# A change to a kernel

A Trainium2 kernel in raw Bass. Each change is traced through the code before it is run; then its result is given, and at the end why.

## The inputs

From the reference program:

~~~python
D_MODEL = 1024
BATCH = 1
SEQ = 256
DEPTH = 1
HEAD_DIM = 64
A_Q_HEADS = D_MODEL // HEAD_DIM
A_KV_HEADS = A_Q_HEADS // 4
A_HALF_WINDOW = 128
B_GROUPS = ((128, 1), (512, 4), (2048, 16))
B_HEADS_PER_GROUP = 4
B_N_HEADS = B_HEADS_PER_GROUP * len(B_GROUPS)
TOTAL_BIAS_HEADS = A_Q_HEADS + B_N_HEADS
N_BUCKETS = 32
MAX_DISTANCE = 1024
N_EXPERTS = 32
TOP_K = 4
D_FF = D_MODEL
SWIGLU_LIMIT = 7.0
SWIGLU_ALPHA = 1.702
EPS = 1e-5
NEG_INF = -1e30
A_Q_W = A_Q_HEADS * HEAD_DIM
A_KV_W = A_KV_HEADS * HEAD_DIM
B_QKV_W = B_N_HEADS * HEAD_DIM
B_OUT_W = B_HEADS_PER_GROUP * HEAD_DIM
IN_WIDTHS = (A_Q_W, A_KV_W, A_KV_W, B_QKV_W, B_QKV_W, B_QKV_W, D_MODEL, D_MODEL)
IN_WIDTH = sum(IN_WIDTHS)
kernel_name = "hybrid_gated_window_dilated_attn_moe"
_drawn_inputs = setup_inputs
def setup_inputs(seed: int = 0) -> dict:
    key = jax.random.key(seed)
    ks = jax.random.split(key, 20)
    nrm = jax.random.normal
    f32 = jnp.float32
    Ly = DEPTH
    return {
        "x": nrm(ks[0], (BATCH, SEQ, D_MODEL), f32),
        "norm_mix": 1.0 + 0.02 * nrm(ks[1], (Ly, D_MODEL), f32),
        "w_in": nrm(ks[2], (Ly, D_MODEL, IN_WIDTH), f32) * D_MODEL ** -0.5,
        "b_in": 0.02 * nrm(ks[3], (Ly, IN_WIDTH), f32),
        "sinks": 0.5 * nrm(ks[4], (Ly, A_Q_HEADS), f32),
        "rel_bias": 0.2 * nrm(ks[5], (N_BUCKETS, TOTAL_BIAS_HEADS), f32),
        "w_branch_a": nrm(ks[6], (Ly, A_Q_W, D_MODEL), f32) * A_Q_W ** -0.5,
        "w_branch_b": nrm(ks[7], (Ly, B_OUT_W, D_MODEL), f32) * B_OUT_W ** -0.5,
        "w_out": nrm(ks[8], (Ly, D_MODEL, D_MODEL), f32) * D_MODEL ** -0.5,
        "norm_ffn": 1.0 + 0.02 * nrm(ks[9], (Ly, D_MODEL), f32),
        "router_w": nrm(ks[10], (Ly, D_MODEL, N_EXPERTS), f32) * D_MODEL ** -0.5,
        "router_b": 0.01 * nrm(ks[11], (Ly, N_EXPERTS), f32),
        "w_gate": nrm(ks[12], (Ly, N_EXPERTS, D_MODEL, D_FF), f32) * D_MODEL ** -0.5,
        "b_gate": 0.01 * nrm(ks[13], (Ly, N_EXPERTS, D_FF), f32),
        "w_up": nrm(ks[14], (Ly, N_EXPERTS, D_MODEL, D_FF), f32) * D_MODEL ** -0.5,
        "b_up": 0.01 * nrm(ks[15], (Ly, N_EXPERTS, D_FF), f32),
        "w_down": nrm(ks[16], (Ly, N_EXPERTS, D_FF, D_MODEL), f32) * D_FF ** -0.5,
        "b_down": 0.01 * nrm(ks[17], (Ly, N_EXPERTS, D_MODEL), f32),
        "norm_final": 1.0 + 0.02 * nrm(ks[18], (D_MODEL,), f32),
    }
def setup_inputs(seed=0):
    import zlib
    import numpy as np
    out = dict(_drawn_inputs(seed))
    spreads = {}
    factors = {'sinks': 64.0,
     'b_gate': 25.131,
     'b_up': 36.86,
     'b_down': 24.117,
     'norm_final': 24.43,
     'norm_mix': 2.826,
     'router_b': 4.802}
    for name, (base, spread) in spreads.items():
        noise = np.random.default_rng([zlib.crc32(name.encode()), seed]).standard_normal(out[name].shape)
        drawn = base * np.exp(spread * noise) if base else spread * noise
        out[name] = __import__('jax').numpy.asarray(drawn.astype(out[name].dtype))
    for name, factor in factors.items():
        out[name] = (out[name] * factor).astype(out[name].dtype)
    return out
~~~

## The kernel

This version passes the check below. Parts that the changes do not touch are left out, as marked.

~~~python
from contextlib import ExitStack
import numpy as np
import concourse.bass as bass
from concourse import mybir
F32 = mybir.dt.float32
F32R = mybir.dt.float32r
I32 = mybir.dt.int32
ALU = mybir.AluOpType
ACT = mybir.ActivationFunctionType
AX = mybir.AxisListType
P = 128
BANK = 512
S, D = 256, 1024
TT = S // P
KC = D // P
DH = 64
QA, KVA = 16, 4
HB, NG = 4, 3
DILATION = (1, 4, 16)
B_HALF = 64
A_HALF = 128
NU = QA + HB * NG
BUCKETS, MAX_DISTANCE = 32, 1024
E, TOPK = 32, 4
CAP = 64
PASSES = S // CAP
FAR = 1000.0
LIMIT, ALPHA, EPS, NEG = 7.0, 1.702, 1e-5, -1e30
SCALE = DH ** -0.5
T_QA, T_KA, T_VA, T_QB, T_KB, T_VB, T_GA, T_GB, T_END = np.cumsum(
    [0, QA * DH, KVA * DH, KVA * DH, HB * NG * DH, HB * NG * DH, HB * NG * DH, D, D]) // P
IN_WIDTH = int(T_END) * P
SLOT = 2 * D
PIECE = SLOT // KC
_QA, _KA, _VA, _QB, _KB, _VB, _GA, _GB, _WB = (int(t) * P // PIECE for t in (
    T_QA, T_KA, T_VA, T_QB, T_KB, T_VB, T_GA, T_GB, T_END))
ORDER = [*range(_QB, _GA), *range(_KA, _QB), *range(_QA, _KA), *range(_GA, _WB)]
Q_B, K_B, V_B, K_A, V_A, Q_A, GATE_A, GATE_B, W_B = *(ORDER.index(p) for p in (_QB, _KB, _VB, _KA, _VA, _QA, _GA, _GB)), _WB
W_A = W_B + 1
W_OUT = W_A + D // PIECE
N_PIECES = W_OUT + D // PIECE
RAW, SPLIT = 3, 3
ROWS = 4
PARTS = KC // ROWS
LOADS = 3 * PARTS
RING = 40 // ROWS
PASS_LOADS = E * LOADS
PAIRS = E // 2
TURN_EXPERTS = 10
TURN_LOADS = TURN_EXPERTS * LOADS
HEAD = 2
TURNS = (E - HEAD) // TURN_EXPERTS
LAST_TWO = [(E - 2, j) for j in range(2 * PARTS)] + [(E - 1, j) for j in range(2 * PARTS)] + [
    (e, j) for e in (E - 2, E - 1) for j in range(2 * PARTS, LOADS)]
assert TURN_LOADS % RING == 0 and HEAD + TURNS * TURN_EXPERTS == E and RING <= HEAD * LOADS
def t5_buckets(rel):
    half = BUCKETS // 2
    exact = half // 2
    n = np.abs(rel)
    large = exact + (np.log(np.maximum(n, 1) / exact) / np.log(MAX_DISTANCE / exact) * (half - exact)).astype(np.int32)
    return (np.where(rel > 0, half, 0) + np.where(n < exact, n, np.minimum(large, half - 1))).astype(np.int32)
def constants():
    square = np.zeros((P, 4 * P), np.float32)
# ... lines 64 to 74 left out
def build(nc, io, out, scratch):
    def chunk(k):
        return slice(k * P, (k + 1) * P)
    def in_order(o):
        return o.rearrange("p (i c) -> p i c", c=ROWS)
    def by_chunk(o):
        return o.rearrange("p (c i) -> p i c", c=ROWS)
    def rows_of(k):
        return slice(k // ROWS * ROWS * P + k % ROWS, (k // ROWS + 1) * ROWS * P, ROWS)
    B_PAIRS = 2 * NG
    N_PAIRS = B_PAIRS + QA // 2
    FIRST_SLOT = K_A
    MIXED = 2 + QA // 2
    def heads_of(w):
        return QA + w % NG * HB + w // NG * 2 if w < B_PAIRS else 2 * (w - B_PAIRS)
    def tile_of(w):
        return w % NG * 2 + w // NG if w < B_PAIRS else w - B_PAIRS
    def mixed_by(j):
        return NG * (j + 1) if j < 2 else B_PAIRS + j - 1
    def mixed_chunk(j):
        return KC + j if j < 2 else j - 2
    N_GATE = W_B - GATE_A
    ctx = ExitStack()
    def sem(name):
        return ctx.enter_context(nc.semaphore(name))
    def area(at):
        here = [at]
        def place(name, shape, dt=F32):
            t = nc.alloc_sbuf_tensor_at(name, shape, dt, offset=here[0])
            here[0] += -(-int(np.prod(shape[1:])) * 4 // 32) * 32
            return t
        return place, here
    with ctx:
        psum = ctx.enter_context(nc.psum_tensor("psum", [P, 8 * BANK], F32))
        def bank(i, n=1):
            return psum[:, i * BANK:(i + n) * BANK]
# ... lines 111 to 134 left out
        PROBS = 4
# ... lines 136 to 142 left out
        ident, tri, ones, slots = (square[:, i, :] for i in range(4))
# ... lines 144 to 159 left out
        rank = place("rank", [P, TT, PASSES * E + 2])
# ... lines 161 to 164 left out
        weights = place("weights", [P, TT, E])
# ... lines 166 to 170 left out
        hidden_ahead = place("hidden_ahead", [P, KC, CAP])
# ... lines 172 to 196 left out
        gu = nc.alloc_sbuf_tensor_at("gu", [P, D], F32, offset=at_down_bias - D * 4)
# ... lines 198 to 209 left out
        gate_c, hidden = guT[:, :, 0, :], guT[:, :, 1, :]
# ... lines 211 to 215 left out
        y_half = place("y_half", [P, BANK])
        spreadT = place("spreadT", [P, S])
        spread = place("spread", [P, TT, 2 * CAP])
# ... lines 219 to 221 left out
        def raw_place(p):
            return (p - (N_PIECES - RAW)) % RAW
        def split_place(p):
            return p % SPLIT
# ... lines 226 to 229 left out
        slot = [nc.alloc_sbuf_tensor_at(f"slot{i}", [P, ROWS, D], F32, offset=at) for i, at in enumerate(at_slot)]
# ... lines 231 to 239 left out
        sumsq_done, vec, x2_up = sem("sumsq_done"), sem("vec"), sem("x2_up")
# ... lines 241 to 266 left out
        used = sem("used")
        first_used, early_in = sem("first_used"), sem("early_in")
        xT_half, gu_half = sem("xT_half"), sem("gu_half")
        gather_half = sem("gather_half")
        pick_done, spread_done, gather_up, xT_done, spreadT_up, spreadT_done = (sem(n) for n in (
            "pick_done", "spread_done", "gather_up", "xT_done", "spreadT_up", "spreadT_done"))
        gu_left, gu_right, guT_up, guT_done, gate_done, sig_done, up_done, gated_done, hidden_done, y_copied = (
            sem(n) for n in ("gu_left", "gu_right", "guT_up", "guT_done", "gate_done", "sig_done", "up_done",
                             "gated_done", "hidden_done", "y_copied"))
        y_up, result_done, y_out = sem("y_up"), sem("result_done"), sem("y_out")
        block = ctx.enter_context(nc.Block())
        def is_value(p):
            return V_B <= p < K_A or p == V_A
        def n_values(p):
            return sum(is_value(i) for i in range(p))
        def split(p):
            return (lo_done, p) if p else (first_lo, 1)
        def place_of(n):
            return n % RING, n // RING
        def arrivals(i):
            return len(range(i, PASS_LOADS - 1, RING))
        def last_before(n):
            return max(range(n, PASS_LOADS, RING))
        PROJ, SCORE, TURN, PV = (0, 1), (2, 3), (4, 5), (6, 7)
        BRANCH_B, BRANCH_A = (2, 3, 1, 0), (2, 3)
        GU_BIAS, COLUMNS, TABLE = 4, 6, 7
        TABLE_PIECE = 2
        GU, GATHER, DOWN, Y = 0, 2, 3, 4
        LOGITS, RANKS, COUNT = (0, 1), (0, 2), 1
        def window(w, i, iq):
            return windows[:, w % 2, i, iq * P:iq * P + S]
        def mixed(j):
            return (mixB_hi[:, j, :], mixB_lo[:, j, :]) if j < 2 else (mixA_hi[:, j - 2, :], mixA_lo[:, j - 2, :])
        def mix_bank(j):
            return bank(PV[j % 2])[:, 0:S]
        @block.sync
        def _(sp):
# ... lines 304 to 336 left out
            def load(n, e, j=None):
                j = n % LOADS if j is None else j
                h, w = (j // 2, weights_of[j % 2]) if j < 2 * PARTS else (j - 2 * PARTS, weights_of[2])
                src = w[e, h] if isinstance(e, int) else w[bass.ds(e, 1), h].rearrange("o p n -> (o p) n")
                i, _ = place_of(n)
                sp.dma_start(slot[i][:, :, :].rearrange("p c n -> p (c n)"), src).then_inc(slot_in[i], 16)
# ... lines 343 to 362 left out
            def load_half(n, half, arrived):
                c = slice(half * ROWS // 2, (half + 1) * ROWS // 2)
                sp.dma_start(slot[n % RING][:, c, :], weights_of[2][n // LOADS, n % LOADS - 2 * PARTS].rearrange(
                    "p (c n) -> p c n", c=ROWS)[:, c, :]).then_inc(arrived, 16)
            def load_tenth(i):
                for n in range(i * RING // 10, (i + 1) * RING // 10):
                    load(n, n // LOADS)
# ... lines 370 to 393 left out
            load_tenth(8)
            sp.wait_ge(x2_up, TT)
            load_tenth(9)
            sp.wait_ge(sumsq_done, TT + 1)
            sp.dma_start(down_bias[:, :], io["b_down"][0]).then_inc(down_bias_in, 16)
            sp.wait_ge(first_used, 1)
            for n in range(RING, RING + 2):
                load_half(n, 0, early_in)
            sp.wait_ge(used, 2)
            for n in range(RING, RING + 2):
                load_half(n, 1, slot_in[n % RING])
            for n in range(RING + 2, HEAD * LOADS):
                sp.wait_ge(used, n - RING + 1)
                load(n, n // LOADS)
            with sp.Fori(0, TURNS - 1) as i:
# ... lines 409 to 412 left out
            with sp.If(n > 0):
                with sp.Fori(1, n + 1) as p:
                    for m in range(HEAD * LOADS):
                        if m < RING:
                            sp.wait_ge(used, p * PASS_LOADS + (last_before(m) + 1 - PASS_LOADS))
                        else:
                            sp.wait_ge(used, p * PASS_LOADS + (m - RING + 1))
                        load(m, m // LOADS)
                    with sp.Fori(0, TURNS - 1) as i:
                        load_turn(p * PASS_LOADS, i)
                    load_turn(p * PASS_LOADS, TURNS - 1, final=True)
            sp.wait_ge(used, n * PASS_LOADS + (PASS_LOADS - LOADS))
            sp.dma_start(gain_final, io["norm_final"].unsqueeze(0).to_broadcast([P, D])).then_inc(gain_in, 16)
            for tt in range(TT):
# ... lines 427 to 430 left out
        def _(pool):
            pool.wait_ge(first_hi, 1)
            nc.gpsimd.tensor_tensor(piece_lo[:, 0, :], raw[:, raw_place(0), :], piece_hi[:, 0, :].bitcast(F32),
                                    ALU.subtract).then_inc(first_lo, 1)
            pool.wait_ge(table_out, 16)
            for w in range(N_PAIRS):
                if w >= 2:
                    pool.wait_ge(logits_done, w - 1)
                src = bass.AP(scratch.tensor, heads_of(w) * 2 * S, [[1, P], [2 * S, 2], [1, 3 * P]])
                pool.dma_start(windows[:, w % 2, :, :], src).then_inc(window_in[w % 2], 16)
            pool.wait_ge(x2_up, TT)
            nc.gpsimd.memset(y_half[:, :], 0.0).then_inc(y_copied, 1)
            nc.gpsimd.memset(spreadT[:, :], 0.0).then_inc(spreadT_done, 1)
        @block.scalar
        def _(act):
            squared = [0]
            def root_of_sum(at):
                squared[0] += 1
                act.wait_ge(sumsq_done, squared[0])
                nc.scalar.activation(stats[:, at:at + 1], stats[:, at:at + 1], ACT.Sqrt, bias=eps[:, :],
                                     scale=1.0 / D).then_inc(root_done, 1)
            def split_hi(p):
                if p >= N_PIECES:
                    return
                act.wait_ge(raw_in[p % RAW], 16 * (p // RAW + 1))
                if p >= SPLIT:
                    act.wait_ge(piece_up, p - SPLIT + 1)
                nc.scalar.copy(piece_hi[:, p % SPLIT, :], raw[:, raw_place(p), :]).then_inc(hi_done, 1)
            def load_table(i, function):
                nc.scalar.activation(unused[:, i:i + 1], one[:, :], function)
# ... lines 461 to 512 left out
            def copy_turned(w):
                if w >= 2:
                    act.wait_ge(weighed, w - 1)
                for i in range(2):
                    act.wait_ge(turned_up, 2 * w + i + 1)
                    nc.scalar.copy(probsT[:, w % 2, i].rearrange("p a b -> p (a b)"),
                                   bank(TURN[i])).then_inc(turned_copied, 1)
            def mix_hi(j):
                act.wait_ge(weighed, mixed_by(j))
                nc.scalar.copy(mixed(j)[0][:, ::-1], mix_bank(j)).then_inc(mix_hi_done, 1)
            def mixes_after(w):
                return [j for j in range(MIXED) if mixed_by(j) == w + 1]
            def gate(i):
                v = gates[:, i].rearrange("p f s -> p (f s)")
                nc.scalar.activation(v, v, ACT.Sigmoid).then_inc(gates_done, 1)
# ... lines 528 to 570 left out
            for tt in range(TT):
                act.wait_ge(x2_up, tt + 1)
                nc.scalar.copy(by_chunk(h2[:, tt, 0:BANK]), in_order(bank(Y + 2 * tt))).then_inc(h2_left, 1)
                act.wait_ge(h2_left, tt + 1)
                act.wait_ge(h2_right, tt + 1)
                nc.scalar.activation(squares[tt][:, :], h2[:, tt, :], ACT.Square,
                                     accum_out=stats[:, 8 + tt:9 + tt]).then_inc(sumsq_done, 1)
                act.wait_ge(h2T_up, 2 * tt + 1)
                nc.scalar.copy(h2T[tt][:, 0:KC // 2, :], bank(2 * tt).rearrange("p (c s) -> p c s", s=P)).then_inc(h2T_left, 1)
                root_of_sum(8 + tt)
            for tt in range(TT):
# ... lines 582 to 584 left out
            def copy_gathered(pair):
                for k in range(KC):
                    if k == 0:
                        act.wait_ge(gather_half, pair + 1)
                    if k == KC // 2:
                        act.wait_ge(gather_up, pair + 1)
                    at = k % (KC // 2) * 2 * CAP
                    last = nc.scalar.activation(xT[:, k, :], bank(DOWN if k < KC // 2 else GATHER)[:, at:at + 2 * CAP],
                                                ACT.Copy, scale=gain_ffn[:, k:k + 1])
                    if k == KC // 2 - 1:
                        last.then_inc(xT_half, 1)
                last.then_inc(xT_done, 1)
            copy_gathered(0)
            act.wait_ge(passes_done, 1)
            n_passes = act.value_load(further[0:1, 0:1], min_val=0, max_val=PASSES - 1) + 1
            load_table(2, ACT.Sigmoid)
            with act.Fori(0, n_passes) as p:
# ... lines 602 to 605 left out
                def copy_left(it):
                    act.wait_ge(gu_half, it + 1)
                    nc.scalar.copy(by_chunk(gu[:, 0:BANK]), in_order(bank(GU))).then_inc(gu_left, 1)
                def sigmoids(it):
                    for half in range(2):
                        f = slice(half * KC // 2, (half + 1) * KC // 2)
                        act.wait_ge(gate_done, 2 * it + half + 1)
                        nc.scalar.activation(sig[:, f, :], gate_c[:, f, :], ACT.Sigmoid, scale=ALPHA).then_inc(sig_done, 1)
                with act.Fori(0, PAIRS - 1) as t:
                    for odd in range(2):
# ... lines 616 to 618 left out
                        if odd:
                            act.wait_ge(used, it * LOADS + 2 * PARTS)
                            copy_gathered(pair + 1)
                        sigmoids(it)
                        act.wait_ge(used, (it + 1) * LOADS)
                        nc.scalar.copy(y_half[:, :], bank(DOWN)).then_inc(y_copied, 1)
                pair = p * PAIRS + (PAIRS - 1)
                it = pair * 2
                copy_left(it)
                sigmoids(it)
                copy_left(it + 1)
                act.wait_ge(used, it * LOADS + 4 * PARTS)
                copy_gathered(pair + 1)
                sigmoids(it + 1)
                act.wait_ge(used, it * LOADS + 5 * PARTS)
                nc.scalar.copy(y_half[:, :], bank(DOWN)).then_inc(y_copied, 1)
                act.wait_ge(weightT_done, p + 1)
                nc.scalar.activation(once[:, :], once[:, :], ACT.Copy, scale=0.0).then_inc(once_done, 1)
            load_table(3, ACT.Sqrt)
            for tt in range(TT):
                act.wait_ge(y_up, tt + 1)
                nc.scalar.activation(h2[:, tt, :], bank(Y + 2 * tt, 2), ACT.Square,
                                     accum_out=stats[:, 16 + tt:17 + tt]).then_inc(sumsq_done, 1)
                root_of_sum(16 + tt)
        @block.tensor
        def _(pe):
            mm, tr = nc.tensor.matmul, nc.tensor.transpose
            def mm3(o, a_hi, a_lo, b_hi, b_lo, first, last, **more):
                mm(o, a_hi, b_hi, start=first, stop=False, **more)
                mm(o, a_hi, b_lo, start=False, stop=False, **more)
                return mm(o, a_lo, b_hi, start=False, stop=last, **more)
            pe.wait_ge(square_in, 16)
            pe.wait_ge(rows_in, 32)
            nr = int(T_END) + KC
            tr(bank(COLUMNS)[:, 0:nr], rows[:, :], ident[0:nr, 0:nr]).then_inc(columns_up, 1)
            for tt in range(TT):
                pe.wait_ge(h_done, tt + 1)
# ... lines 656 to 660 left out
            def project(p):
# ... lines 662 to 664 left out
                if p >= 1:
                    done = max(done, 1)
                    pe.wait_ge(qkv_copied, done - n_values(done))
                if n_values(done) > 0:
                    pe.wait_ge(values_copied, n_values(done))
                if p - 1 > GATE_A:
                    pe.wait_ge(gate_copied, p - 1 - GATE_A)
# ... lines 672 to 674 left out
                if p == 0:
                    def term(w, x, first, last, x_done=None):
                        for c in range(KC):
                            if x_done is not None:
                                pe.wait_ge(x_done, c + 1)
                            for k in range(2):
                                done = mm(bank(PROJ[k])[:, 0:S], w[:, c, k * P:(k + 1) * P], x[:, c, :],
                                          start=first and c == 0, stop=last and c == KC - 1)
                        return done
# ... lines 684 to 686 left out
                    pe.wait_ge(*split(0))
                    term(lo, hT_hi, False, True).then_inc(piece_up, 1)
                    return
                for k in range(2):
# ... lines 691 to 716 left out
            def turn(w):
                pe.wait_ge(norm_done, w + 1)
                for i in range(2):
                    if w >= 1:
                        pe.wait_ge(turned_copied, 2 * w - 1 + i)
                    for jt in range(TT):
                        for iq in range(2):
                            at = jt * S + iq * P
                            last = tr(bank(TURN[i])[:, at:at + P], probs[:, w % PROBS, i, iq, jt * P:(jt + 1) * P], ident)
                    last.then_inc(turned_up, 1)
# ... lines 727 to 757 left out
            def parts(p, c):
                pe.wait_ge(*split(p))
                return (piece_hi[:, p % SPLIT, :].rearrange("p (c n) -> p c n", c=c),
                        piece_lo[:, p % SPLIT, :].rearrange("p (c n) -> p c n", c=c))
            hi, lo = parts(W_B, 2)
            pe.wait_ge(mix_lo_done, 2)
            def branch_b(k):
                if k >= 2:
                    pe.wait_ge(gate_copied, N_GATE)
                for f in (2 * k, 2 * k + 1):
                    for c in range(2):
                        o = bank(BRANCH_B[k])[:, f % 2 * S:(f % 2 + 1) * S]
                        r = slice(f * P, (f + 1) * P)
                        last = mm3(o, hi[:, c, r], lo[:, c, r], mixB_hi[:, c, :], mixB_lo[:, c, :], c == 0, c == 1)
                last.then_inc(branch_b_up if k < 3 else piece_up, 1)
# ... lines 773 to 801 left out
            def turn_tokens(tt):
                for c in range(KC):
                    if c % 4 == 0:
                        pe.wait_ge((h2_left, h2_right)[c // 4], tt + 1)
                    last = tr(bank(2 * tt + c // 4)[:, (c % 4) * P:(c % 4 + 1) * P], h2[:, tt, chunk(c)], ident)
                    if c % 4 == 3:
                        last.then_inc(h2T_up, 1)
            def route(tt):
                for c in range(KC):
                    if c % 4 == 0:
                        pe.wait_ge((h2T_left, h2T_right)[c // 4], tt + 1)
                    last = mm(bank(LOGITS[tt])[:, 0:E], h2T[tt][:, c, :], router[:, c, :], start=c == 0, stop=c == KC - 1)
                last.then_inc(logits_up, 1)
# ... lines 815 to 819 left out
            for m in range(N_PIECES - W_OUT):
                hi, lo = parts(W_OUT + m, 2)
                pe.wait_ge(merged_lo_done, m + 1)
                for tt in range(TT):
# ... lines 824 to 832 left out
                    if W_OUT + m == N_PIECES - 1:
                        last.then_inc(x2_up, 1)
                if W_OUT + m < N_PIECES - 1:
                    last.then_inc(piece_up, 1)
            def keep_clock(to, n):
                for _ in range(n):
                    mm(bank(to), ident, h2[:, 0, 0:BANK], start=True, stop=True)
            pe.wait_ge(router_done, 1)
            route(0)
            turn_tokens(1)
            route(1)
            pe.wait_ge(chosen_done, 1)
            mm(bank(RANKS[0])[:, 0:E], tri, chosen[:, 0, :], start=True, stop=True).then_inc(rank_up, 1)
            mm(bank(RANKS[1])[:, 0:E], ones, chosen[:, 0, :], start=True, stop=False)
            keep_clock(DOWN, 1)
            pe.wait_ge(above_done, 2)
            mm(bank(RANKS[1])[:, 0:E], tri, above[:, 1, :], start=False, stop=False)
            pe.wait_ge(edge_done, 2)
            mm(bank(RANKS[1])[:, 0:E], tri, at_edge[:, 1, :], start=False, stop=True).then_inc(rank_up, 1)
            pe.wait_ge(chosen_done, 2)
            mm(bank(COUNT)[:, 0:E], ones, chosen[:, 0, :], start=True, stop=False)
            mm(bank(COUNT)[:, 0:E], ones, chosen[:, 1, :], start=False, stop=True).then_inc(count_up, 1)
            def gather(pair):
                pe.wait_ge(pick_done, pair + 1)
                for c in range(KC):
                    o = bank(DOWN if c < KC // 2 else GATHER)[:, c % (KC // 2) * 2 * CAP:(c % (KC // 2) + 1) * 2 * CAP]
                    for tt in range(TT):
                        last = mm(o, h2[:, tt, chunk(c)], pick[:, tt, :], start=tt == 0, stop=tt == TT - 1)
                    if c == KC // 2 - 1:
                        last.then_inc(gather_half, 1)
                last.then_inc(gather_up, 1)
            def turn_spread(it):
                pe.wait_ge(spread_done, it + 1)
                for tt in range(TT):
                    last = tr(bank(GATHER)[:, tt * P:(tt + 1) * P], spread[:, tt, :], ident)
                last.then_inc(spreadT_up, 1)
            def add_to_tokens(tt):
                for half in range(2):
                    r = slice(half * CAP, (half + 1) * CAP)
                    last = mm(bank(Y + 2 * tt + half), spreadT[r, tt * P:(tt + 1) * P], y_half[r, :],
                              start=False, stop=False, skip_group_check=True)
                return last
            def turn_gate_up(it, half):
                pe.wait_ge((gu_left, gu_right)[half], it + 1)
                for c in range(half * KC // 2, (half + 1) * KC // 2):
                    last = tr(bank(GU + half)[:, (c % 4) * P:(c % 4 + 1) * P], gu[:, chunk(c)], ident)
                last.then_inc(guT_up, 1)
            def add_down_bias(p):
                pe.wait_ge(weightT_done, p + 1)
                pe.wait_ge(down_bias_in, 16)
                for tt in range(TT):
                    for nb in range(2):
                        mm(bank(Y + 2 * tt + nb), weightT[:, tt * P:(tt + 1) * P],
                           down_bias[:, nb * BANK:(nb + 1) * BANK], start=False, stop=False, skip_group_check=True)
            def arrived(p, n, later):
                i, turns = place_of(n)
                pe.wait_ge(slot_in[i], 16 * (p * arrivals(i) + later + (turns + 1)))
                return slot[i]
            def y_taken(it):
                pe.wait_ge(y_copied, it + 1)
                pe.wait_ge(spreadT_done, it + 1)
            def gate_up(p, it, odd, pair, n0, later, y_before, gathers, first=False):
                for h in range(PARTS):
                    if not odd:
                        pe.wait_ge((xT_half, xT_done)[2 * h // PARTS], pair + 1)
                    gate, up = arrived(p, n0 + 2 * h, later), arrived(p, n0 + 2 * h + 1, later)
                    inner = [(c, nb) for c in range(ROWS) for nb in range(2)]
                    if h == PARTS - 1:
                        inner = [(c, nb) for nb in range(2) for c in range(ROWS)]
                    for c, nb in inner:
                        k = h * ROWS + c
                        x_k = xT[:, k, odd * CAP:(odd + 1) * CAP]
                        cols = slice(nb * BANK, (nb + 1) * BANK)
                        mm(bank(GU + nb)[0:CAP, :], x_k, gate[:, c, cols], start=k == 0, stop=k == KC - 1)
                        done = mm(bank(GU + nb)[CAP:P, :], x_k, up[:, c, cols], start=k == 0, stop=k == KC - 1)
                        if k == KC - 1 and nb == 0:
                            done.then_inc(gu_half, 1)
                        if first and k == ROWS // 2 - 1 and nb == 1:
                            done.then_inc(first_used, 1)
                    done.then_inc(used, 2)
                    if gathers and h == PARTS // 2 - 1:
                        y_taken(y_before)
                        gather(pair + 1)
                    if first and h == PARTS // 2 - 1:
                        pe.wait_ge(weight_done, 1)
                        for tt in range(TT):
                            last = tr(bank(DOWN)[0:E, tt * P:(tt + 1) * P], weights[:, tt, :], ident)
                        last.then_inc(weightT_up, 1)
            def down_part(o, h, down, values, before_chunk):
                for c in range(ROWS):
                    k = h * ROWS + c
                    before_chunk(k)
                    for half in range(2):
                        done = mm(o[half * CAP:(half + 1) * CAP, :], values[:, k, :],
                                  down[:, c, half * BANK:(half + 1) * BANK], start=k == 0, stop=k == KC - 1)
                done.then_inc(used, 1)
            def step(p, e, n0, later, first=False, bias=False):
                it = p * E + e
                odd = n0 // LOADS % 2
                pair = p * PAIRS + (e - odd) // 2 if isinstance(e, int) else (it - odd) // 2
                if first:
                    y_taken(it)
                gate_up(p, it, odd, pair, n0, later, it, odd, first)
                turn_gate_up(it, 0)
                y_taken(it)
                add_to_tokens(0)
                turn_gate_up(it, 1)
                add_to_tokens(1)
                if bias:
                    add_down_bias(p)
                if first:
                    pe.wait_ge(weightT_done, p + 1)
                def before_chunk(k):
                    if k == 0 and odd:
                        pe.wait_ge(xT_half, pair + 2)
                    if k == KC - 2:
                        if odd:
                            pe.wait_ge(xT_done, pair + 2)
                        turn_spread(it)
                if bias:
                    pe.wait_ge(early_in, 32)
                for h in range(PARTS):
                    pe.wait_ge(hidden_done, 2 * it + 2 * h // PARTS + 1)
                    down_part(bank(DOWN), h, arrived(p, n0 + 2 * PARTS + h, later), hidden, before_chunk)
            def last_two(p, n0, later):
                it, pair = p * E + (E - 2), p * PAIRS + (PAIRS - 1)
                gate_up(p, it, 0, pair, n0, later, it, True)
                turn_gate_up(it, 0)
                y_taken(it)
                add_to_tokens(0)
                turn_gate_up(it, 1)
                add_to_tokens(1)
                pe.wait_ge(guT_done, 2 * it + 2)
                gate_up(p, it + 1, 1, pair, n0 + 2 * PARTS, later, it, False)
                turn_gate_up(it + 1, 0)
                turn_gate_up(it + 1, 1)
                def before_chunk(k):
                    if k == 0:
                        pe.wait_ge(xT_half, pair + 2)
                    if k == KC - 2:
                        pe.wait_ge(xT_done, pair + 2)
                        turn_spread(it)
                for h in range(PARTS):
                    pe.wait_ge(hidden_done, 2 * it + 2 * h // PARTS + 1)
                    down_part(bank(DOWN), h, arrived(p, n0 + 4 * PARTS + h, later), hidden_ahead, before_chunk)
                for h in range(PARTS):
                    pe.wait_ge(hidden_done, 2 * it + 2 + 2 * h // PARTS + 1)
                    if h < PARTS - 1:
                        down_part(bank(GU), h, arrived(p, n0 + 5 * PARTS + h, later), hidden, lambda k: None)
                        continue
                    y_taken(it + 1)
                    for tt in range(TT):
                        add_to_tokens(tt)
                    turn_spread(it + 1)
                    def halves(k):
                        c = k - h * ROWS
                        if c % (ROWS // 2) == 0:
                            pe.wait_ge(last_in[c // (ROWS // 2)], 16 * (p + 1))
                    down_part(bank(GU), h, slot[place_of(n0 + 5 * PARTS + h)[0]], hidden, halves)
            gather(0)
            pe.wait_ge(passes_done, 1)
            n_passes = pe.value_load(further[0:1, 0:1], min_val=0, max_val=PASSES - 1) + 1
            with pe.Fori(0, n_passes) as p:
                for e in range(HEAD):
                    step(p, e, e * LOADS, 0, first=e == 0, bias=e == HEAD - 1)
                def turn(i, final=False):
                    for k in range(TURN_EXPERTS - 2 * final):
                        step(p, i * TURN_EXPERTS + (HEAD + k), (HEAD + k) * LOADS, i * (TURN_LOADS // RING))
                    if final:
                        last_two(p, (HEAD + TURN_EXPERTS - 2) * LOADS, i * (TURN_LOADS // RING))
                with pe.Fori(0, TURNS - 1) as i:
                    turn(i)
                turn(TURNS - 1, final=True)
            pe.wait_ge(y_copied, n_passes * E + 1)
            pe.wait_ge(spreadT_done, n_passes * E + 1)
            for tt in range(TT):
                add_to_tokens(tt).then_inc(y_up, 1)
        @block.vector
        def _(dve):
            v = nc.vector
            done = [0]
            def step(ins):
                done[0] += 1
                ins.then_inc(vec, 1)
                dve.wait_ge(vec, done[0])
            def inverse_rms(at, n):
                dve.wait_ge(root_done, n)
                step(v.reciprocal(stats[:, at:at + 1], stats[:, at:at + 1]))
            def split_lo(p):
                if p >= N_PIECES:
                    return
                dve.wait_ge(hi_done, p)
                v.tensor_tensor(piece_lo[:, p % SPLIT, :], raw[:, raw_place(p), :],
                                piece_hi[:, p % SPLIT, :].bitcast(F32), ALU.subtract).then_inc(lo_done, 1)
# ... lines 1027 to 1029 left out
            for tt in range(TT):
                inverse_rms(tt, tt + 1)
                v.tensor_scalar(h[:, tt, :], x_sb[:, tt, :], stats[:, tt:tt + 1], None, ALU.mult).then_inc(h_done, 1)
            dve.wait_ge(columns_up, 1)
            for t0, t1, scale in ((T_QA, T_KA, SCALE), (T_KA, T_QB, 1.0), (T_QB, T_KB, SCALE), (T_KB, T_END + KC, 1.0)):
# ... lines 1035 to 1045 left out
            def copy_gates(p):
                dve.wait_ge(piece_up, p + 1)
                for k in range(2):
                    t = 2 * ORDER[p] + k
                    f = t - int(T_GA)
                    last = v.tensor_scalar(gates[:, f // KC, f % KC, :], bank(PROJ[p % 2])[:, k * S:(k + 1) * S],
                                           columns[:, t:t + 1], None, ALU.add)
                last.then_inc(gate_copied, 1)
# ... lines 1054 to 1099 left out
            def mix_lo(j):
                dve.wait_ge(mix_hi_done, j + 1)
                hi, lo = mixed(j)
                v.tensor_tensor(lo[:, ::-1], mix_bank(j), hi[:, ::-1].bitcast(F32), ALU.subtract).then_inc(mix_lo_done, 1)
            def mixes_after(w):
                return [j for j in range(MIXED) if mixed_by(j) == w + 1]
            for p in range(1, SPLIT):
                split_lo(p)
            def copy_values(p):
                dve.wait_ge(sinks_in, 48)
                dve.wait_ge(piece_up, p + 1)
                r0 = 0 if p == V_A else (1 + p - V_B) * PIECE
                dst = va[:, :, :] if p == V_A else vb[:, :, (p - V_B) * PIECE:(p - V_B + 1) * PIECE]
                v.tensor_tensor(dst, bank(PROJ[p % 2]).rearrange("p (k s) -> p k s", k=2),
                                value_bias[:, r0:r0 + PIECE].unsqueeze(1).to_broadcast([P, TT, PIECE]),
                                ALU.add).then_inc(values_copied, 1)
# ... lines 1116 to 1173 left out
            def copy_right(tt):
                dve.wait_ge(x2_up, tt + 1)
                v.tensor_copy(by_chunk(h2[:, tt, BANK:D]), in_order(bank(Y + 2 * tt + 1))).then_inc(h2_right, 1)
            def copy_turned_right(tt):
                dve.wait_ge(h2T_up, 2 * tt + 2)
                v.tensor_copy(h2T[tt][:, KC // 2:, :],
                              bank(2 * tt + 1).rearrange("p (c s) -> p c s", s=P)).then_inc(h2T_right, 1)
            def first_choice(tt):
                inverse_rms(8 + tt, TT + tt + 1)
                dve.wait_ge(logits_up, tt + 1)
                step(v.scalar_tensor_tensor(logits[:, tt, :], bank(LOGITS[tt])[:, 0:E], stats[:, 8 + tt:9 + tt],
                                            router_bias[:, :], ALU.mult, ALU.add))
                step(v.max(top8[:, tt, :], logits[:, tt, :]))
                fourth = top8[:, tt, TOPK - 1:TOPK]
                v.tensor_scalar(at_edge[:, tt, :], logits[:, tt, :], fourth, None, ALU.is_equal)
                v.tensor_scalar(above[:, tt, :], logits[:, tt, :], fourth, None, ALU.is_gt).then_inc(above_done, 1)
            def count_edge(tt):
                dve.wait_ge(above_done, tt + 1)
                step(v.tensor_reduce(few[:, 2 + tt:3 + tt], above[:, tt, :], AX.X, ALU.add))
                v.tensor_scalar(few[:, tt:tt + 1], top8[:, tt, 0:1], -1.0, None, ALU.mult).then_inc(shift_done, 1)
                step(v.tensor_tensor_scan(running[:, tt, :], ones[:, 0:E], at_edge[:, tt, :], few[:, 2 + tt:3 + tt],
                                          ALU.mult, ALU.add))
            def final_choice(tt):
                v.scalar_tensor_tensor(at_edge[:, tt, :], running[:, tt, :], float(TOPK), at_edge[:, tt, :],
                                       ALU.is_le, ALU.mult).then_inc(edge_done, 1)
                dve.wait_ge(edge_done, tt + 1)
                v.tensor_tensor(chosen[:, tt, :], above[:, tt, :], at_edge[:, tt, :], ALU.add).then_inc(chosen_done, 1)
                dve.wait_ge(chosen_done, tt + 1)
                step(v.tensor_scalar(running[:, tt, :], chosen[:, tt, :], -FAR, FAR, ALU.mult, ALU.add))
            def rank_of(tt):
                dve.wait_ge(rank_up, tt + 1)
                step(v.tensor_tensor(rank[:, tt, 0:E], running[:, tt, :], bank(RANKS[tt])[:, 0:E], ALU.add))
# ... lines 1206 to 1217 left out
            def build_pick(pair):
                for k in range(2):
                    for tt in range(TT):
                        last = v.tensor_scalar(pick[:, tt, k * CAP:(k + 1) * CAP], slots[:, 0:CAP],
                                               rank[:, tt, bass.ds(2 * pair + k, 1)], stats[:, 8 + tt:9 + tt],
                                               ALU.is_equal, ALU.mult)
                last.then_inc(pick_done, 1)
            def build_spread(it, e):
                for tt in range(TT):
                    last = v.tensor_scalar(spread[:, tt, :], slots, rank[:, tt, bass.ds(it, 1)],
                                           weights[:, tt, bass.ds(e, 1)], ALU.is_equal, ALU.mult)
                last.then_inc(spread_done, 1)
            build_pick(0)
            for p in range(1, PASSES):
# ... lines 1232 to 1236 left out
            v.tensor_tensor(weights[:, :, :], weights[:, :, :], few[:, 4:4 + TT].unsqueeze(2).to_broadcast([P, TT, E]),
                            ALU.mult).then_inc(weight_done, 1)
            dve.wait_ge(weight_done, 1)
            dve.wait_ge(count_up, 1)
# ... lines 1241 to 1246 left out
            with dve.Fori(0, n_passes) as p:
                def swiglu(it, e, gate_up_used, result):
                    dve.wait_ge(used, gate_up_used)
                    v.tensor_copy(by_chunk(gu[:, BANK:D]), in_order(bank(GU + 1))).then_inc(gu_right, 1)
                    for half in range(2):
                        f = slice(half * KC // 2, (half + 1) * KC // 2)
                        n = 2 * it + half + 1
                        dve.wait_ge(guT_up, n)
                        v.tensor_tensor(guT[:, f, :, :].rearrange("p c j s -> p (c j) s"),
                                        bank(GU + half).rearrange("p (k s) -> p k s", s=CAP),
                                        gu_bias[:, bass.ds(e, 1), f, :].rearrange("p o c j -> p (o c j)").unsqueeze(2)
                                        .to_broadcast([P, KC, CAP]), ALU.add).then_inc(guT_done, 1)
                        dve.wait_ge(guT_done, n)
                        v.tensor_scalar(gate_c[:, f, :], gate_c[:, f, :], LIMIT, None, ALU.min).then_inc(gate_done, 1)
                        v.tensor_scalar(hidden[:, f, :], hidden[:, f, :], -LIMIT, LIMIT, ALU.max,
                                        ALU.min).then_inc(up_done, 1)
                        dve.wait_ge(up_done, n)
                        dve.wait_ge(gate_done, n)
                        v.scalar_tensor_tensor(hidden[:, f, :], hidden[:, f, :], 1.0, gate_c[:, f, :], ALU.add,
                                               ALU.mult).then_inc(gated_done, 1)
                        dve.wait_ge(gated_done, n)
                        dve.wait_ge(sig_done, n)
                        v.tensor_tensor(result[:, f, :], hidden[:, f, :], sig[:, f, :], ALU.mult).then_inc(hidden_done, 1)
                def copy_spread(it):
                    dve.wait_ge(spreadT_up, it + 1)
                    v.tensor_copy(spreadT[:, :], bank(GATHER)[:, 0:S]).then_inc(spreadT_done, 1)
                with dve.Fori(0, PAIRS - 1) as t:
                    for odd in range(2):
# ... lines 1275 to 1278 left out
                            build_pick(pair + 1)
                        swiglu(it, e, it * LOADS + 2 * PARTS, hidden)
                        build_spread(it, e)
                        copy_spread(it)
                pair = p * PAIRS + (PAIRS - 1)
                it = pair * 2
                dve.wait_ge(gather_up, pair + 1)
                build_pick(pair + 1)
                swiglu(it, E - 2, it * LOADS + 2 * PARTS, hidden_ahead)
                build_spread(it, E - 2)
                swiglu(it + 1, E - 1, it * LOADS + 4 * PARTS, hidden)
                copy_spread(it)
                build_spread(it + 1, E - 1)
                copy_spread(it + 1)
                dve.wait_ge(used, (it + 2) * LOADS)
                v.tensor_copy(y_half[:, :], bank(GU)).then_inc(y_copied, 1)
            dve.wait_ge(gain_in, 16)
            for tt in range(TT):
                inverse_rms(16 + tt, 2 * TT + tt + 1)
                v.scalar_tensor_tensor(h2[:, tt, :], bank(Y + 2 * tt, 2), stats[:, 16 + tt:17 + tt], gain_final[:, :],
                                       ALU.mult, ALU.mult).then_inc(result_done, 1)
INPUTS = ["x", "norm_mix", "w_in", "b_in", "sinks", "rel_bias", "w_branch_a", "w_branch_b", "w_out", "norm_ffn",
          "router_w", "router_b", "w_gate", "b_gate", "w_up", "b_up", "w_down", "b_down", "norm_final"]
def kernel(**inputs):
    import concourse.bacc as bacc
# ... lines 1304 to 1308 left out
    for name, a in given.items():
        arrays[f"in_{name}"] = a
        io[name] = nc.dram_tensor(f"in_{name}", a.shape, mybir.dt.from_np(a.dtype), kind="ExternalInput").ap()
    out = nc.dram_tensor("out", (1, S, D), F32, kind="ExternalOutput").ap()
    scratch = nc.dram_tensor("bias_table", (NU, 2 * S), F32, kind="Internal").ap()
# ... lines 1314 to 1317 left out
~~~

## The check

Each version is built for the chip and then run in the instruction-level simulator with its race detector on. The run must end, and the outputs must be finite and agree with the reference within bounds. A version can fail by a data race, a semaphore race, a deadlock, NaN or inf, wrong values, a read of memory that it has not written, or a refusal by the build. The simulator fills memory that was never written with NaN and refuses most reads of bytes that still belong to an earlier tile.

## Change 1, to the kernel above

~~~diff
--- before.py
+++ after.py
@@ -51,7 +51,7 @@
 HEAD = 2
 TURNS = (E - HEAD) // TURN_EXPERTS
 LAST_TWO = [(E - 2, j) for j in range(2 * PARTS)] + [(E - 1, j) for j in range(2 * PARTS)] + [
-    (e, j) for e in (E - 2, E - 1) for j in range(2 * PARTS, LOADS)]
+    (e, j) for j in range(2 * PARTS, LOADS) for e in (E - 2, E - 1)]
 assert TURN_LOADS % RING == 0 and HEAD + TURNS * TURN_EXPERTS == E and RING <= HEAD * LOADS
 def t5_buckets(rel):
     half = BUCKETS // 2
@@ -438,9 +438,6 @@
                     pool.wait_ge(logits_done, w - 1)
                 src = bass.AP(scratch.tensor, heads_of(w) * 2 * S, [[1, P], [2 * S, 2], [1, 3 * P]])
                 pool.dma_start(windows[:, w % 2, :, :], src).then_inc(window_in[w % 2], 16)
-            pool.wait_ge(x2_up, TT)
-            nc.gpsimd.memset(y_half[:, :], 0.0).then_inc(y_copied, 1)
-            nc.gpsimd.memset(spreadT[:, :], 0.0).then_inc(spreadT_done, 1)
         @block.scalar
         def _(act):
             squared = [0]
@@ -630,13 +627,13 @@
                 act.wait_ge(used, it * LOADS + 4 * PARTS)
                 copy_gathered(pair + 1)
                 sigmoids(it + 1)
-                act.wait_ge(used, it * LOADS + 5 * PARTS)
-                nc.scalar.copy(y_half[:, :], bank(DOWN)).then_inc(y_copied, 1)
+                act.wait_ge(used, (it + 2) * LOADS)
+                nc.scalar.copy(gu[:, 0:BANK], bank(DOWN)).then_inc(y_copied, 1)
                 act.wait_ge(weightT_done, p + 1)
                 nc.scalar.activation(once[:, :], once[:, :], ACT.Copy, scale=0.0).then_inc(once_done, 1)
             load_table(3, ACT.Sqrt)
             for tt in range(TT):
-                act.wait_ge(y_up, tt + 1)
+                act.wait_ge(y_up, n_passes * TT + (tt + 1 - TT))
                 nc.scalar.activation(h2[:, tt, :], bank(Y + 2 * tt, 2), ACT.Square,
                                      accum_out=stats[:, 16 + tt:17 + tt]).then_inc(sumsq_done, 1)
                 root_of_sum(16 + tt)
@@ -840,11 +837,12 @@
             pe.wait_ge(router_done, 1)
             route(0)
             turn_tokens(1)
+            keep_clock(LOGITS[1], 1)
             route(1)
             pe.wait_ge(chosen_done, 1)
             mm(bank(RANKS[0])[:, 0:E], tri, chosen[:, 0, :], start=True, stop=True).then_inc(rank_up, 1)
             mm(bank(RANKS[1])[:, 0:E], ones, chosen[:, 0, :], start=True, stop=False)
-            keep_clock(DOWN, 1)
+            keep_clock(DOWN, 3)
             pe.wait_ge(above_done, 2)
             mm(bank(RANKS[1])[:, 0:E], tri, above[:, 1, :], start=False, stop=False)
             pe.wait_ge(edge_done, 2)
@@ -852,6 +850,7 @@
             pe.wait_ge(chosen_done, 2)
             mm(bank(COUNT)[:, 0:E], ones, chosen[:, 0, :], start=True, stop=False)
             mm(bank(COUNT)[:, 0:E], ones, chosen[:, 1, :], start=False, stop=True).then_inc(count_up, 1)
+            keep_clock(DOWN, 2)
             def gather(pair):
                 pe.wait_ge(pick_done, pair + 1)
                 for c in range(KC):
@@ -889,8 +888,8 @@
                 pe.wait_ge(slot_in[i], 16 * (p * arrivals(i) + later + (turns + 1)))
                 return slot[i]
             def y_taken(it):
-                pe.wait_ge(y_copied, it + 1)
-                pe.wait_ge(spreadT_done, it + 1)
+                pe.wait_ge(y_copied, it)
+                pe.wait_ge(spreadT_done, it)
             def gate_up(p, it, odd, pair, n0, later, y_before, gathers, first=False):
                 for h in range(PARTS):
                     if not odd:
@@ -930,14 +929,14 @@
                 it = p * E + e
                 odd = n0 // LOADS % 2
                 pair = p * PAIRS + (e - odd) // 2 if isinstance(e, int) else (it - odd) // 2
-                if first:
-                    y_taken(it)
                 gate_up(p, it, odd, pair, n0, later, it, odd, first)
                 turn_gate_up(it, 0)
-                y_taken(it)
-                add_to_tokens(0)
+                if not first:
+                    y_taken(it)
+                    add_to_tokens(0)
                 turn_gate_up(it, 1)
-                add_to_tokens(1)
+                if not first:
+                    add_to_tokens(1)
                 if bias:
                     add_down_bias(p)
                 if first:
@@ -966,29 +965,32 @@
                 gate_up(p, it + 1, 1, pair, n0 + 2 * PARTS, later, it, False)
                 turn_gate_up(it + 1, 0)
                 turn_gate_up(it + 1, 1)
-                def before_chunk(k):
-                    if k == 0:
-                        pe.wait_ge(xT_half, pair + 2)
-                    if k == KC - 2:
-                        pe.wait_ge(xT_done, pair + 2)
-                        turn_spread(it)
-                for h in range(PARTS):
-                    pe.wait_ge(hidden_done, 2 * it + 2 * h // PARTS + 1)
-                    down_part(bank(DOWN), h, arrived(p, n0 + 4 * PARTS + h, later), hidden_ahead, before_chunk)
+                pe.wait_ge(xT_half, pair + 2)
+                pe.wait_ge(xT_done, pair + 2)
                 for h in range(PARTS):
                     pe.wait_ge(hidden_done, 2 * it + 2 + 2 * h // PARTS + 1)
-                    if h < PARTS - 1:
-                        down_part(bank(GU), h, arrived(p, n0 + 5 * PARTS + h, later), hidden, lambda k: None)
-                        continue
-                    y_taken(it + 1)
-                    for tt in range(TT):
-                        add_to_tokens(tt)
-                    turn_spread(it + 1)
-                    def halves(k):
-                        c = k - h * ROWS
-                        if c % (ROWS // 2) == 0:
+                    n = n0 + 4 * PARTS + 2 * h
+                    first = arrived(p, n, later)
+                    second = arrived(p, n + 1, later) if h < PARTS - 1 else slot[place_of(n + 1)[0]]
+                    if h == PARTS - 1:
+                        pe.wait_ge(spread_done, it + 2)
+                        for tt in range(TT):
+                            last = tr(bank(GU + 1)[:, tt * P:(tt + 1) * P], spread[:, tt, :], ident)
+                        last.then_inc(spreadT_up, 2)
+                    for c in range(ROWS):
+                        k = h * ROWS + c
+                        if h == PARTS - 1 and c % (ROWS // 2) == 0:
                             pe.wait_ge(last_in[c // (ROWS // 2)], 16 * (p + 1))
-                    down_part(bank(GU), h, slot[place_of(n0 + 5 * PARTS + h)[0]], hidden, halves)
+                        for o, cols in ((bank(DOWN), slice(0, BANK)), (bank(GATHER), slice(BANK, D))):
+                            mm(o[0:CAP, :], hidden_ahead[:, k, :], first[:, c, cols], start=k == 0, stop=k == KC - 1)
+                            done = mm(o[CAP:P, :], hidden[:, k, :], second[:, c, cols], start=k == 0, stop=k == KC - 1)
+                    done.then_inc(used, 2)
+                y_taken(it + 2)
+                for tt in range(TT):
+                    for nb in range(2):
+                        last = mm(bank(Y + 2 * tt + nb), spreadT[:, tt * P:(tt + 1) * P], gu[:, nb * BANK:(nb + 1) * BANK],
+                                  start=False, stop=False, skip_group_check=True)
+                    last.then_inc(y_up, 1)
             gather(0)
             pe.wait_ge(passes_done, 1)
             n_passes = pe.value_load(further[0:1, 0:1], min_val=0, max_val=PASSES - 1) + 1
@@ -1003,10 +1005,6 @@
                 with pe.Fori(0, TURNS - 1) as i:
                     turn(i)
                 turn(TURNS - 1, final=True)
-            pe.wait_ge(y_copied, n_passes * E + 1)
-            pe.wait_ge(spreadT_done, n_passes * E + 1)
-            for tt in range(TT):
-                add_to_tokens(tt).then_inc(y_up, 1)
         @block.vector
         def _(dve):
             v = nc.vector
@@ -1285,13 +1283,17 @@
                 dve.wait_ge(gather_up, pair + 1)
                 build_pick(pair + 1)
                 swiglu(it, E - 2, it * LOADS + 2 * PARTS, hidden_ahead)
-                build_spread(it, E - 2)
                 swiglu(it + 1, E - 1, it * LOADS + 4 * PARTS, hidden)
-                copy_spread(it)
-                build_spread(it + 1, E - 1)
-                copy_spread(it + 1)
+                for tt in range(TT):
+                    for k in range(2):
+                        last = v.tensor_scalar(spread[:, tt, k * CAP:(k + 1) * CAP], slots[:, 0:CAP],
+                                               rank[:, tt, bass.ds(it + k, 1)], weights[:, tt, E - 2 + k:E - 1 + k],
+                                               ALU.is_equal, ALU.mult)
+                last.then_inc(spread_done, 2)
+                dve.wait_ge(spreadT_up, it + 2)
+                v.tensor_copy(spreadT[:, :], bank(GU + 1)[:, 0:S]).then_inc(spreadT_done, 2)
                 dve.wait_ge(used, (it + 2) * LOADS)
-                v.tensor_copy(y_half[:, :], bank(GU)).then_inc(y_copied, 1)
+                v.tensor_copy(gu[:, BANK:D], bank(GATHER)).then_inc(y_copied, 1)
             dve.wait_ge(gain_in, 16)
             for tt in range(TT):
                 inverse_rms(16 + tt, 2 * TT + tt + 1)
~~~

### Trace

1. Hunks in order.
- `LAST_TWO`: the last four down loads become (30,4),(31,4),(30,5),(31,5).
- Pool: the `x2_up` wait and the zero fills of `y_half` and `spreadT`, with one increment each, are gone.
- Scalar: the final copy moves from `y_half` to `gu[:, 0:BANK]` and waits for `used` of the whole pair. The `y_up` target becomes `n_passes * TT + (tt + 1 - TT)`.
- Tensor: `keep_clock` is added on bank 1, extended on bank 3, and added after the counts. `y_taken` drops by one. The first step does no add. `last_two` computes both down products together in DOWN and GATHER, turns `spread` into GU + 1 and adds with K = 128. The adds after the loop are gone.
- Vector: one combined `spread`, increments of 2, `spreadT` from GU + 1, and `gu[:, BANK:D]` from GATHER.

2. Constants: KC = 8, ROWS = 4, PARTS = 2, LOADS = 6, RING = 10, PASS_LOADS = 192. In the last turn i = 2, n0 = 60 and `later` = 12, so `last_two` covers loads 180 to 191.

3. Do loads and reads agree? At h = 0, `n = n0 + 4 * PARTS + 2 * h` is 68, so the loads are 188 and 189: (30,4) and (31,4), ROWS block 0 of each expert. At h = 1 they are 190 and 191: (30,5) and (31,5). `first` goes with `hidden_ahead` (expert 30) and `second` with `hidden` (expert 31). Load 190 is slot 0, and its wait is 16*(20p + 12 + 8) = 16*(20p + 20). `arrivals(0)` is len(range(0,191,10)) = 20, which fits. Load 191 remains (31,5) and keeps its `last_in` waits at c = 0 and c = 2. `load_turn` is left out, so its use of the list is not visible.

4. Does `used` still add up? Two `gate_up` calls give 4 + 4, and two rounds of `done.then_inc(used, 2)` give 4, so the pair gives 12 and the pass 192. Under the ring rule, load 191 needs `used` of 182, reached in the first `gate_up`. The increment comes after both slots of a round were read. The `gain_final` DMA waits for 186, which the unchanged second `gate_up` reaches as before.

5. `y_copied` and `spreadT_done` without the initial 1. Step 0 skips `y_taken`. Step 1 waits for 1, which Scalar gives after `used` >= 6 and Vector through `copy_spread(0)`. A middle step, it = 15, waits for 15, covering products 0 to 14. `last_two` has it = 30 and waits for 30, then adds product 29. At the end Scalar gives one and Vector one to `y_copied`, making 32, while Vector adds 2 to `spreadT_done`, making 32. `y_taken(it + 2)` asks for exactly 32. In pass 1, step 32 skips its wait and step 33 waits for 33. Can one engine's increment stand in for the other's? The wait for 32 needs both, and neither final increment can occur before `used` reaches 192, after the wait for 30 was met.

6. Were the zero fills the only first writers? Step 0 no longer reads either buffer. The first add is in step 1, after Scalar writes all 128 rows of `y_half` and Vector all of `spreadT`. Both engines passed their own `x2_up` waits earlier. Pool has no later instruction. Closed.

7. Does step 0 lose protection of DOWN or GATHER? In pass 0, `gate_up` waits for `xT_half` before the weight transposes into DOWN, and for `xT_done` before `turn_spread(0)` uses GATHER. The step waits for `weightT_done` before its down product. In pass 1 the previous readers are the two copies into `gu`, and `y_taken(32)` at the end of the previous pass covers both.

8. DOWN and GATHER in `last_two`. Before `gather(pair + 1)` comes `y_taken(30)`, so product 29 and spread 29 are out. Scalar's `copy_gathered(pair + 1)` then reads both banks, and gives `xT_half` and `xT_done` the value pair + 2. `pe.wait_ge(xT_done, pair + 2)` precedes the first new matmul. Rows 0:64 and 64:128 are different quadrants, so `start` on one does not clear the other's bits. Each group runs k = 0 to 7.

9. GU + 1 for the spread transpose: is anyone still reading it? Vector reads it for `gu_right` and again in the second half of `swiglu(it + 1)`. At h = 1 the wait is `hidden_done` >= 2*it + 4, which follows both reads. `spread_done` goes 30 to 32 and the wait is it + 2 = 32. `spreadT_up` goes to 32 and Vector waits for 32. The next writer, pass 1's `gate_up`, follows the `spreadT_done` wait.

10. Is `gu` free when written? Its last readers are `turn_gate_up(it + 1, ...)`. Both writers wait for `used` at (it + 2)*LOADS, on a later matmul; the Trainium skill's TensorE page says matmuls start and complete in program order. The halves are disjoint. The K = 128 matmuls read it after `y_copied` of 32. The next writes wait for `gu_half` and `used` from later matmuls. Scalar reads bank 3 while Vector reads bank 2, so there is no bank conflict.

11. Values. `spread` columns 0:64 match `rank` of it with weight 30, and columns 64:128 match it + 1 with weight 31. Transposed, rows 0:64 belong to expert 30, as do DOWN and GATHER rows 0:64. `gu` columns 0:512 are output 0:512 and 512:1024 the rest, matching `bank(Y + 2 * tt + nb)`. `bass.ds(it + k, 1)` tops out inside PASSES*E + 2. The sum over 128 rows adds both experts once. Products 0 to 29 were added earlier.

12. Reuse of `spread` and `spreadT`: `spreadT_up` of 30 was awaited in `copy_spread(29)`, so `spread` is free. The new `spreadT` write waits for 32, after the adds of product 29 in Tensor order.

13. Cycle check: Scalar's `sigmoids` and Vector's `swiglu` need only the earlier transposes. Vector then builds `spread`; Tensor transposes and raises `used`; both copies run; Tensor adds. No wait points back.

14. `y_up` rises by 2 per pass. With n passes Scalar waits for 2n - 1 and 2n, the last pass's own increments. A negative constant beside a register product already occurs on sync (191 - 192). While Scalar reads banks 4 and 5, Tensor may write 6 and 7. Vector follows `root_done`.

15. `keep_clock(LOGITS[1], 1)` writes bank 1. Does Vector still read the turned tokens there? `route(0)` waited for `h2T_right` >= 1, so no. `turn_tokens(1)` uses banks 2 and 3. `route(1)` restarts bank 1 on the same engine. The bank 3 calls come after `route(1)` waited for `h2T_right` >= 2. `gather(0)` restarts bank 3, while the open group is in bank 2. `h2[:, 0, 0:BANK]` was already written.

16. Nothing found fails. The riskiest access is the pair of down products written into DOWN and GATHER and passed through `gu`; `pe.wait_ge(xT_done, pair + 2)` and `y_taken(it + 2)` close it. What remains uncertain is the left-out `load_turn` and the buffer placements. The forecast is a pass.

Verdict before the run: it passes the check (chance of passing: 88 in 100).

### Result

The version passed the check.

## Why change 1 passed

A near version failed with a data race:

~~~text
RaceCondition: Single-core race (core 0)
WRITE(spreadT_114) without proper synchronization with prior op WRITE(spreadT_114) which is Pool instruction #22, but this WRITE is only synchronized with Pool instructions through #6.
Prior Instruction I-1413 :  PL Memset out=[dt.float32@spreadT_114_set:[[256, 128], [1, 256]]] mode=Const constant=0  update:S[spreadT_done]++1
Current Instruction I-6950 : DVE TensorCopy wait:S[spreadT_up]>=R[DVE_tmp_6947] out=[dt.float32@spreadT_114_set:[[256, 128], [1, 256]]] in=[dt.float32@psum_set+1024:[[4096, 128], [1, 256]]]  update:S[spreadT_done]++1
~~~

From that version to this one:

~~~diff
--- before.py
+++ after.py
@@ -439,7 +439,4 @@
                 src = bass.AP(scratch.tensor, heads_of(w) * 2 * S, [[1, P], [2 * S, 2], [1, 3 * P]])
                 pool.dma_start(windows[:, w % 2, :, :], src).then_inc(window_in[w % 2], 16)
-            pool.wait_ge(x2_up, TT)
-            nc.gpsimd.memset(y_half[:, :], 0.0).then_inc(y_copied, 1)
-            nc.gpsimd.memset(spreadT[:, :], 0.0).then_inc(spreadT_done, 1)
         @block.scalar
         def _(act):
@@ -892,6 +889,6 @@
                 return slot[i]
             def y_taken(it):
-                pe.wait_ge(y_copied, it + 1)
-                pe.wait_ge(spreadT_done, it + 1)
+                pe.wait_ge(y_copied, it)
+                pe.wait_ge(spreadT_done, it)
             def gate_up(p, it, odd, pair, n0, later, y_before, gathers, first=False):
                 for h in range(PARTS):
@@ -989,5 +986,5 @@
                             done = mm(o[CAP:P, :], hidden[:, k, :], second[:, c, cols], start=k == 0, stop=k == KC - 1)
                     done.then_inc(used, 2)
-                y_taken(it + 1)
+                y_taken(it + 2)
                 for tt in range(TT):
                     for nb in range(2):
~~~

The easiest break was the first write of `spreadT` and `y_half`. In the starting kernel Pool zero-filled both, and `if first: y_taken(it)` made Tensor wait for those fills (values of 1) before step 0. Vector's first `copy_spread` waits on `spreadT_up`, which Tensor raises later, so the order reached Vector through Tensor.

The near version kept the Pool memsets, but its step 0 had no `y_taken`. Its message names that pair: `Memset` on `spreadT` by Pool, then the Vector `TensorCopy` waiting only on `spreadT_up`, synchronised with Pool only through #6. Its `y_copied` memset likely had the same gap towards Scalar's first copy.

This version deletes both memsets. With `if not first`, the first add is in step 1, where `y_taken(1)` waits for 1, given by Scalar's full copy and Vector's full copy. No earlier writer remains to race.

The counts now close exactly: 30 before the last pair, 32 after it, and `y_taken(it + 2)` asks for 32. In the near version the fill made the `y_copied` total 33, while `y_taken(it + 1)` also asked for 32, so one of the two final copies could have met it (not run separately). The deciding rule, that two writes of the same bytes need a semaphore path between engines, comes from the message and the code.

On a chip. No chip run of this version is shown, and a pass in the simulator leaves that open.

The trace in hindsight. The forecast was right. Step 6 decided it, asking whether the fills were the only first writers and closing on step 1's reads; step 5 closed the counts at 30 and 32, with both final `y_copied` increments needed. One side claim is false. Step 13: "need only the earlier transposes"; `swiglu` also waits on `used` (`gate_up_used`) and `sig_done`. Those come from earlier matmuls and Scalar's sigmoids, so the finding of no cycle stands. Step 3 left `load_turn` open and step 16 the buffer placements; the pass settles both for the simulator run.

To carry over. When a change drops the wait that ordered an initial fill before the first overwrite, check that the fill goes too, and recount every wait on the semaphore it incremented, above all one that two engines' increments must meet together.
